# A change to a kernel

A Trainium2 kernel in Tile. Each change is traced through the code before it is run; then its result is given, and at the end why.

## The inputs

From the reference program:

~~~python
D_MODEL = 1024
BATCH = 1
SEQ = 256
DEPTH = 2
GRID_W = 64
CTX_LEN = 256
EPS = 1e-6
N_DIR = 2
D_CONV = D_MODEL // 4
D_MLSTM = D_MODEL // 2
D_LRU = D_MODEL // 4
D_MIX = D_CONV + D_MLSTM + D_LRU
CONV_WIDTH = 31
MLSTM_HEADS = 4
MLSTM_HD = D_MLSTM // MLSTM_HEADS
MLSTM_CHUNK = 128
LRU_HEADS = 4
LRU_BW = D_LRU // LRU_HEADS
LRU_CONV_WIDTH = 4
LRU_C = 8.0
SPLITS = (D_CONV, D_CONV, D_MLSTM, D_MLSTM, D_MLSTM, D_MLSTM,
          N_DIR * MLSTM_HEADS, N_DIR * MLSTM_HEADS, D_LRU, D_LRU)
IN_COLS = sum(SPLITS)
N_GROUPS = 4
EXPERTS_PER_GROUP = 4
N_EXPERTS = N_GROUPS * EXPERTS_PER_GROUP
TOP_K = 2
D_EXPERT = 512
kernel_name = 'hybrid_conv_mlstm_rglru_hmoe_dit'
~~~

The reference program's inputs, by name, type and shape:

~~~text
x: float32 [1, 256, 1024]
c: float32 [1, 1024]
ctx: float32 [1, 256, 1024]
c_ctx: float32 [1024]
w_mod: float32 [2, 1024, 6144]
b_mod: float32 [2, 6144]
norm1_g: float32 [2, 1024]
norm2_g: float32 [2, 1024]
w_in: float32 [2, 1024, 3088]
conv_w: float32 [2, 31, 256]
conv_b: float32 [2, 256]
conv_ln_g: float32 [2, 256]
conv_ln_b: float32 [2, 256]
mlstm_b_i: float32 [2, 2, 4]
mlstm_b_f: float32 [2, 2, 4]
mlstm_norm_g: float32 [2, 512]
lru_conv_w: float32 [2, 2, 4, 256]
lru_conv_b: float32 [2, 2, 256]
lru_w_a: float32 [2, 2, 4, 64, 64]
lru_b_a: float32 [2, 2, 256]
lru_w_x: float32 [2, 2, 4, 64, 64]
lru_b_x: float32 [2, 2, 256]
lru_lambda: float32 [2, 2, 256]
w_out: float32 [2, 1024, 1024]
w_rg: float32 [2, 1024, 4]
b_rg: float32 [2, 4]
w_re: float32 [2, 1024, 16]
b_re: float32 [2, 16]
w_gate: float32 [2, 16, 1024, 512]
w_up: float32 [2, 16, 1024, 512]
w_down: float32 [2, 16, 512, 1024]
final_g: float32 [1024]
~~~

## The kernel

This version passes the check below. Parts that the changes do not touch are left out, as marked.

~~~python
from contextlib import ExitStack
import concourse.bass as bass
import concourse.tile as tile
from concourse import mybir
from concourse._compat import with_exitstack
F32 = mybir.dt.float32
F32R = mybir.dt.float32r
I32 = mybir.dt.int32
AF = mybir.ActivationFunctionType
OP = mybir.AluOpType
AX = mybir.AxisListType
P = 128
D = 1024
KC = 8
NE = 16
EPS = 1e-6
BIG = 1e30
DH = 128
NTAP = 31
C_IDENT, C_MB0, C_MB1, C_TRI0, C_TRI1, C_STRICT, C_IOTA = [128 * i for i in range(7)]
C_MISC = 128 * 7
# ... lines 22 to 27 stand in the diff
def hybrid_kernel(ctx, tc, x, c, cx, c_ctx, w_mod, b_mod, norm1_g, norm2_g, w_in, conv_w, conv_b, conv_ln_g,
                  conv_ln_b, mlstm_b_i, mlstm_b_f, mlstm_norm_g, lru_conv_w, lru_conv_b, lru_w_a, lru_b_a,
                  lru_w_x, lru_b_x, lru_lambda, w_out, w_rg, b_rg, w_re, b_re, w_gate, w_up, w_down, final_g,
                  consts, out, dbg=None):
    nc = tc.nc
    V, S, G, T = nc.vector, nc.scalar, nc.gpsimd, nc.tensor
    keep = ctx.enter_context(tc.tile_pool(name="keep", bufs=1))
    ring = ctx.enter_context(tc.tile_pool(name="ring", bufs=RING))
    dram = ctx.enter_context(tc.tile_pool(name="dram", bufs=1, space=bass.MemoryType.DRAM))
    box = {}
    def show(name, ap):
        if dbg is not None and name in dbg:
            nc.sync.dma_start(dbg[name], ap)
    Yd = dram.tile([NE, P, D], F32, name="Yd", tag="Yd")
    cnt = [0]
    def bank(shape=(P, 512)):
        cnt[0] += 1
        return box["ps"].tile(list(shape), F32, tag="ps", name=f"ps{cnt[0]}", bufs=box["nps"])
    def kt(shape, dt=F32, name=None, tag=None, bufs=1):
        return keep.tile(list(shape), dt, name=name, tag=tag or name, bufs=bufs)
    blob = kt([P, NCONST], name="blob")
    nc.scalar.dma_start(blob[:, 0:P], consts[:, 0:P])
    ident = blob[:, C_IDENT:C_IDENT + P]
    maskb = [blob[:, C_MB0:C_MB0 + P], blob[:, C_MB1:C_MB1 + P]]
    tri = [blob[:, C_TRI0:C_TRI0 + P], blob[:, C_TRI1:C_TRI1 + P]]
    strict = blob[:, C_STRICT:C_STRICT + P]
    iota1 = blob[:, C_IOTA:C_IOTA + P]
    ebase = blob[:, C_MISC:C_MISC + 16]
# ... lines 56 to 61 stand in the diff
        t = (pool or keep).tile([P, 2, D], F32, name=name, tag=tag, bufs=1)
        nc.sync.dma_start(t, halves(a))
        return t
    def pair(tag, name, dt=F32):
        return [kt([P, 4, 512], dt, name=f"{name}{h}", tag=f"{tag}{h}") for h in "ab"]
    ones = kt([P, P], name="ones")
    V.memset(ones, 1.0)
# ... lines 69 to 72 left out
    groups = [
        [("c", rows(c, "o (k p) -> (o k) p", p=P)), ("cc", rows(c_ctx, "(k p) -> k p", p=P))],
# ... lines 75 to 83 left out
    rtall = kt([P, 4, P], name="rtall", tag="uLa")
    rts = []
    for gi, grp in enumerate(groups):
# ... lines 87 to 93 left out
        rts.append((rt, o))
        if gi == 1:
            nc.scalar.dma_start(blob[:, P:], consts[:, P:])
    def columns(gi):
        rt, o = rts[gi]
        pc = kt([P, o], name=f"pc{gi}")
        ps = bank()
        T.transpose(ps[:, :o], rt[:o, :], ident[:o, :o])
        V.tensor_copy(pc, ps[:, :o])
        for name, _ in groups[gi]:
            _, o0, n = col[name]
            col[name] = pc[:, o0:o0 + n]
    cS = kt([P, KC, 32], name="cS")
    V.memset(cS, 0.0)
    cwh = kt([P, 2 * NTAP * 2], name="cwh")
    halfs = {n: kt([P, w], name=f"h_{n}") for n, w in (("lg", 4), ("lb", 4), ("ba", 8), ("bx", 8))}
    scol = kt([P, 8], name="scol")
    snh = kt([P, 8], name="snh")
    def first_columns():
        columns(0)
        S.activation(cS[:, :, 0], col["c"], AF.Silu)
        S.activation(cS[:, :, 1], col["cc"], AF.Silu)
    def other_columns():
# ... lines 117 to 122 left out
        lsp = kt([P, 8], name="lsp")
        lt = kt([P, 8], name="lt")
# ... lines 125 to 127 left out
        S.activation(lsp, lsp, AF.Ln, bias=onec)
        V.tensor_tensor(lsp, lsp, lt, op=OP.add)
        V.tensor_scalar(scol, lsp, -4.0, None, op0=OP.mult)
        V.tensor_scalar(snh, lsp, 2.0, None, op0=OP.mult)
# ... lines 132 to 150 left out
    def split(eng, hi, lo, raw):
        S.copy(hi, raw)
        eng.tensor_tensor(lo, raw, hi.bitcast(F32), op=OP.subtract)
    def wsplit(w, a):
# ... lines 155 to 157 left out
        for hf in range(2):
            sl = slice(4 * hf, 4 * hf + 4)
# ... lines 160 to 164 left out
        ps = bank()
        for hf in range(2):
# ... lines 167 to 171 left out
        mp = tmp.tile([P, 512], F32, tag="t2", name=f"mp{l}_{q}")
# ... lines 173 to 181 left out
        V.tensor_tensor(mc, mc, b.unsqueeze(2).to_broadcast([P, 4, 2]), op=OP.add)
# ... lines 183 to 188 left out
    def gate_rows(l, ch, pool, tag, ms, bufs=1):
        g = {}
        for m in ms:
            t = pool.tile([P, D], F32, tag=tag, name=f"gr{l}_{ch}_{m}", bufs=bufs)
            for hf in range(2):
                ps = bank()
                for f in range(4):
                    k = 8 * ch + 4 * hf + f
                    T.transpose(ps[:, f * P:f * P + P], modc[l][:, k, m:m + 1].to_broadcast([P, P]), ident)
                S.copy(t[:, hf * 512:hf * 512 + 512], ps)
            g[m] = t
        return g
# ... lines 201 to 213 left out
    def norm_T(xs, m, l, sc, ch, dst, lo, c0, perm, tmp):
        for kp in range(4):
# ... lines 216 to 226 left out
                raw = tmp.tile([P, 2, 256], F32, "t2", f"un{cnt[0]}")
            for kk in range(2):
# ... lines 229 to 234 left out
                if kk == 0:
                    S.activation(o, src, AF.Identity, bias=modc[l][:, 8 * ch + k, m:m + 1],
                                 scale=sc[l][:, k, m:m + 1])
# ... lines 238 to 243 left out
        ps = bank()
# ... lines 245 to 250 left out
        sb = tmp.tile([P, 512], F32, tag="t2", name=f"{name}s")
# ... lines 252 to 258 left out
    def mixer(l, hs, fill):
        last = l == 1
# ... lines 261 to 263 left out
        with tc.tile_pool(name=f"mx{l}", bufs=1, reuse_waits="tile") as mx, \
                tc.tile_pool(name=f"mp{l}", bufs=1, space=bass.MemoryType.PSUM, reuse_waits="tile") as mps:
            box["ps"], box["nps"] = mps, 8
            NB = {"t2": 4, "t4": 4, "q4": 6, "sm": 4}
            class tmp:
                @staticmethod
                def tile(shape, dt, tag, name, bufs=None):
                    return mx.tile(list(shape), dt, tag=tag, name=name, bufs=bufs or NB[tag])
            def t4(name, shape):
                return tmp.tile(shape, F32, "t4", f"{name}{l}")
            def q4(name, shape):
                return tmp.tile(shape, F32, "q4", f"{name}{l}")
            def t2(name, shape=(P, 512)):
                return tmp.tile(shape, F32, "t2", f"{name}{l}")
            def sm(name, shape, dt=F32, tag=None):
# ... lines 279 to 286 left out
            if l == 0:
                first_columns()
                mp0 = mod_mm(0, 0, tmp)
                hs = [hload(x, "xl", "hl"), hload(cx, "xc", "B", mx)]
# ... lines 291 to 410 left out
            def lru_taps(ch):
                lr[ch] = xc, th, aa, ti = [q4(f"lr{j}{ch}", [P, 2, 512]) for j in range(4)]
                for d in range(2):
                    ix = (l * 2 + d) * 2 + ch
                    xo = xc[:, d, :].rearrange("p (s t) -> p s t", s=2)
                    for j in range(4):
                        jj = ((l * 2 + d) * 4 + j) * 2 + ch
                        wcol = col["lcw"][:, jj:jj + 1]
                        s0 = j if d == 0 else 6 - j
# ... lines 420 to 424 left out
            def lru_scan(ch):
                xc, th, aa, ti = lr[ch]
# ... lines 427 to 509 left out
                STs[i] = tmp.tile([P, 4, P], F32, "st", f"st{l}_{i}", 2)
# ... lines 511 to 518 left out
            def chunk_a(n):
# ... lines 520 to 522 left out
                for d in range(2):
# ... lines 524 to 534 left out
                    if n < 3:
# ... lines 536 to 542 left out
                        pk = bank([P, 4, P])
                        for hd in range(4):
                            T.transpose(pk[:, hd, :], kT[:, hd, i * P:i * P + P], ident)
                        for hd in range(4):
                            S.activation(kw[:, hd, :], pk[:, hd, :], AF.Copy, scale=nx[:, 8 + hd:9 + hd])
                    if outp:
                        X = X2_[:, d]
                        V.tensor_tensor(X, pM, a4.unsqueeze(2).to_broadcast([P, 4, P]), op=OP.subtract)
                        V.tensor_tensor(X, X, maskb[d][:, None, :].to_broadcast([P, 4, P]), op=OP.max)
                        S.activation(X, X, AF.Exp, scale=-1.0)
                        if n > 0:
                            qs = qs2[:, d]
                            for hd in range(4):
                                S.activation(qs[:, hd, :], pM[:, hd, :], AF.Exp, scale=-1.0,
                                             bias=mbc[d][:, hd:hd + 1])
                            G.tensor_tensor(qs, qs, qT[:, :, i * P:i * P + P], op=OP.mult)
                        V.tensor_tensor(X, X, STs[i], op=OP.mult)
                    ch_[n, d] = (i, outp, nx, kw, X, qs)
                    mbc[d] = nx[:, 4:8]
            def chunk_b(n):
                for d in range(2):
                    i, outp, nx, kw, X, qs = ch_[n, d]
                    Cd = Cs[d]
                    if outp:
                        dn = tmp.tile([P, 8], F32, "dn", f"dn{l}_{n}_{d}", 4)
                        nums = []
                        for hp in range(2):
                            pN = bank([P, 2, 129])
                            for hh in range(2):
                                hd = 2 * hp + hh
                                T.matmul(pN[:, hh, :], X[:, hd, :], va[:, i, hd, :], start=True, stop=(n == 0))
                                if n > 0:
                                    T.matmul(pN[:, hh, :], qs[:, hd, :], Cd[:, hd, :], start=False, stop=True)
                            V.tensor_copy(dn[:, 2 * hp:2 * hp + 2], pN[:, :, 128])
                            nums.append(pN)
                    if n < 3:
                        for hp in range(2):
                            pC = bank([P, 2, 129])
                            for hh in range(2):
                                hd = 2 * hp + hh
                                T.matmul(pC[:, hh, :], kw[:, hd, :], va[:, i, hd, :], start=True, stop=True)
# ... lines 584 to 590 left out
                    if outp:
# ... lines 592 to 594 left out
                        for hd in range(4):
                            src = nums[hd // 2][:, hd % 2, 0:P]
                            o = hacc[:, i, hd * P:hd * P + P]
                            if i not in seen:
                                S.activation(o, src, AF.Copy, scale=dn[:, hd:hd + 1])
                            else:
                                V.scalar_tensor_tensor(o, src, dn[:, hd:hd + 1], o, op0=OP.mult, op1=OP.add)
                        seen.add(i)
            if l == 0:
                z = q4("zero", [P, D])
                G.memset(z, 0.0)
                for e in range(0, NE, 2):
                    for ee in range(2):
                        nc.sync.dma_start(Yd[e + ee, 64:P, :], z[64 * ee:64 * ee + 64, :])
            wvs = [wsplit(w_in[l], 1536 + 256 * hp) for hp in range(2)]
            def v_tile(i):
                ps = znat(wvs, i)
                S.copy(va[:, i, :, 0:P], ps.rearrange("p (h e) -> p h e", h=4))
            sts = (0, 1) if last else (2, 3, 0, 1)
            if not last:
                st_tile(2)
                st_tile(3)
            chunk_a(0)
# ... lines 618 to 629 left out
            xnat = t4("xnat", [P, nto, 256])
            bst = sm("bst", [P, 4, 6])
            bag = sm("bag", [P, 4, 4])
            def ln_in():
                for i in range(nto):
                    ps = bank([P, 2, P])
                    for ch in range(2):
                        T.transpose(ps[:, ch, :], acc[:, ch].rearrange("p s t -> p (s t)")[:, i * P:i * P + P], ident)
# ... lines 638 to 641 left out
                    G.tensor_tensor(bag[:, i, 3:4], bag[:, i, 2:3], mhalf[:, 0:1], op=OP.pow)
                    V.tensor_scalar(xnat[:, i, :], flat, bag[:, i, 0:1], bag[:, i, 3:4], op0=OP.subtract, op1=OP.mult)
            def unperm(t, *src):
                if last:
# ... lines 646 to 648 left out
            def ln_out():
                for ch in range(2):
                    ps = bank()
                    for i in range(nto):
                        T.transpose(ps[:, i * P:i * P + P], xnat[:, i, ch * P:ch * P + P], ident)
                    ci = slice(2 * l + ch, 2 * l + ch + 1)
                    y, th = t2(f"y{ch}"), t2(f"th{ch}")
                    S.activation(th[:, :NO], ps[:, :NO], AF.Tanh, scale=halfs["lg"][:, ci], bias=halfs["lb"][:, ci])
                    S.activation(y[:, :NO], ps[:, :NO], AF.Identity, scale=halfs["lg"][:, ci], bias=halfs["lb"][:, ci])
                    m = t2(f"mc{ch}")
                    o, a, b = unperm(m[:, :NO], th[:, :NO], y[:, :NO])
                    V.scalar_tensor_tensor(o, a, 1.0, b, op0=OP.add, op1=OP.mult)
                    split(V, mixOh[:, ch, :], mixOl[:, ch, :], m[:, :NO])
            wgl = wsplit(w_in[l], 2832)
            mixOh = sm("mixOh", [P, 4, NO], F32R, tag="B")
            mixOl = sm("mixOl", [P, 4, NO], F32R)
            def lru_gate(ch):
                ps = zT(wgl, ch * P, NO)
                g1, g2 = t2(f"g1{ch}"), t2(f"g2{ch}")
                S.copy(g1[:, :NO], ps[:, :NO])
                G.tensor_tensor(g2[:, :NO], g1[:, :NO], g1[:, :NO], op=OP.mult)
                G.tensor_tensor(g2[:, :NO], g2[:, :NO], g1[:, :NO], op=OP.mult)
                V.scalar_tensor_tensor(g2[:, :NO], g2[:, :NO], 0.044715, g1[:, :NO], op0=OP.mult, op1=OP.add)
                S.activation(g2[:, :NO], g2[:, :NO], AF.Tanh, scale=0.7978845608028654)
                V.scalar_tensor_tensor(g1[:, :NO], g2[:, :NO], 1.0, g1[:, :NO], op0=OP.add, op1=OP.mult)
                m = t2(f"ml{ch}")
                o, a, b = unperm(m[:, :NO], rh[:, ch, :], g1[:, :NO])
                V.scalar_tensor_tensor(o, a, 0.5, b, op0=OP.mult, op1=OP.mult)
                split(V, mixOh[:, 2 + ch, :], mixOl[:, 2 + ch, :], m[:, :NO])
# ... lines 678 to 702 left out
            def fin_b(i):
# ... lines 704 to 706 left out
                if last:
# ... lines 708 to 710 left out
                    for hd in range(4):
                        split(V, hi[:, hd], lo[:, hd], src[:, hd])
                else:
                    split(V, mixM[0][:, i], mixM[1][:, i], ps)
            chunk_b(3)
            mixM = [None, None]
            if last:
                mixM[0] = sm("mixMh", [P, 4, NO], F32R, tag="C")
                mixM[1] = sm("mixMl", [P, 4, NO], F32R)
            else:
                mixM[0] = sm("mixMh", [P, nto, 4, P], F32R, tag="C")
                mixM[1] = kt([P, nto, 4, P], F32R, name=f"mixMl{l}", tag="hl")
            ot = (0, 1) if last else (2, 3, 0, 1)
            for n, i in enumerate(ot):
# ... lines 725 to 733 left out
            gr = gate_rows(l, 2, mx, "q4", (0,) if last else (0, 1), NB["q4"])
            wo = {}
            sq = sm("sq", [P, 2, 2, 4])
            box["r"] = {}
            kord = (0, 1, 6, 7, 2, 3, 4, 5)
            def MX(p, k, i):
                if 2 <= k < 6:
                    return mixM[p][:, k - 2, i * P:i * P + P] if last else mixM[p][:, i, k - 2, :]
                return (mixOh, mixOl)[p][:, k % 4, i * P:i * P + P]
            def w_o(qd, ip):
# ... lines 744 to 746 left out
                ps = bank([P, 2, 256])
                for i in range(2):
                    j = 0
                    for a, p in ((hi, 0), (lo, 0), (hi, 1)):
                        for k in kord:
                            T.matmul(ps[:, i, :], MX(p, k, 2 * ip + i), a[:, k, :], start=(j == 0),
                                     stop=(j == 3 * KC - 1))
                            j += 1
                yt = t2(f"yt{qd}{ip}", (P, 2, 256))
                V.tensor_tensor(yt, ps, gr[ip][:, None, 256 * qd:256 * qd + 256].to_broadcast([P, 2, 256]),
                                op=OP.mult)
                hv = hs[ip][:, :, 256 * qd:256 * qd + 256]
                (V if qd == 3 else G).tensor_tensor(hv, hv, yt, op=OP.add)
                for i in range(2):
                    S.activation(yt[:, i, :], hv[:, i, :], AF.Square, accum_out=sq[:, ip, i, qd:qd + 1])
                if qd == 3:
                    box["r"][ip] = rstd_of(None, kt([P, 3, 2], name=f"sq{l}{ip}", tag=f"sq{ip}"), None, sq[:, ip])
            if last:
                hs = [hs[0]]
                for qd in range(4):
                    w_o(qd, 0)
            else:
                hs = [hload(x, "hl", "uLa"), hload(cx, "hc", "uLb")]
                for qd, ip in ((0, 1), (1, 1), (0, 0), (1, 0), (2, 1), (2, 0), (3, 1), (3, 0)):
                    w_o(qd, ip)
            for m, h in enumerate(hs):
                show(f"h{m}_a{l}", h)
        return hs
    def moe(l, hs, fill):
        last = l == 1
        NT = 2 if last else 4
# ... lines 778 to 785 stand in the diff
                @staticmethod
                def tile(shape, dt, tag, name, bufs=None):
                    return mo.tile(list(shape), dt, tag=tag, name=name, bufs=bufs or NB[tag])
            ne = [-1]
            slots = ["m"] * RING2[l] + (["hl", "uTa", "uTb"], ["uLa", "uLb", "uTa", "uTb"])[l]
            n_r = 6 * (OVER + 1) % (len(slots) + RING)
            assert n_r <= RING
            slots = ["r"] * n_r + slots + ["r"] * (RING - n_r)
            def ewt(src, shape):
# ... lines 795 to 799 left out
                elif kind == "m":
                    t = mo.tile(list(shape), F32, tag="w2", name=f"w{wn[0]}", bufs=RING2[l])
                else:
                    t = kt(shape, name=f"w{wn[0]}", tag=kind)
                nc.sync.dma_start(t, src)
                return t
            def pump(n=1):
                for _ in range(n):
                    late = box.pop("late", None)
                    if fill:
                        box["late"] = fill.pop(0)(tmp)
                    if late:
                        late()
            if not last:
                vh = mt("vh", [P, NT, D], F32R)
            pump(2)
            vT = pair("uT", f"vT{l}")
            xs4 = mt("xs4", [P, NT, D], tag="vh" if last else "vl")
            for mm in range(NT // 2 - 1, -1, -1):
                xs = norm_nat(hs[mm], [xs4[:, 2 * mm + i] for i in range(2)], box["r"][mm])
                norm_T(xs, mm, l, s2, 3, vT, None, 256 * mm, False, tmp)
            rs = thin1(box["wr"], [vT], NT, tmp, f"r{l}")
            pl = thin2(rs, NT)
            pump(3)
            lg = mt("lg", [P, NT, 20])
            V.tensor_reduce(lg, pl[:, :, 0:20, :], axis=AX.X, op=OP.add)
            V.tensor_tensor(lg, lg, brt[l][:, None, :].to_broadcast([P, NT, 20]), op=OP.add)
            d4 = desc4[:, None, :].to_broadcast([P, NT, 4])
            def bc(t, n=4):
                return t.unsqueeze(2).to_broadcast([P, NT, n])
            m4 = [mt(f"m4_{j}", [P, NT, 4]) for j in range(6)]
            m1 = [mt(f"m1_{j}", [P, NT]) for j in range(8)]
            def first_max(src, oh, mx_):
                V.tensor_reduce(mx_, src, axis=AX.X, op=OP.max)
                V.tensor_tensor(oh, src, bc(mx_), op=OP.is_ge)
                V.tensor_tensor(oh, oh, d4, op=OP.mult)
                V.tensor_reduce(m1[7], oh, axis=AX.X, op=OP.max)
                V.tensor_tensor(oh, oh, bc(m1[7]), op=OP.is_equal)
            ohg, oh1, oh2, el, eg, el2 = m4
            first_max(lg[:, :, 0:4], ohg, m1[0])
            V.tensor_tensor(eg, lg[:, :, 0:4], bc(m1[0]), op=OP.subtract)
            S.activation(eg, eg, AF.Exp)
            V.tensor_reduce(m1[1], eg, axis=AX.X, op=OP.add)
            e16 = mt("e16", [P, NT, 4, 4])
            V.tensor_tensor(e16, lg[:, :, 4:20].rearrange("p i (g j) -> p i g j", g=4),
                            ohg.unsqueeze(3).to_broadcast([P, NT, 4, 4]), op=OP.mult)
            V.tensor_reduce(el, e16.rearrange("p i g j -> p i j g"), axis=AX.X, op=OP.add)
# ... lines 847 to 849 left out
            A1, A2, AA = [mt(n, [P, NT, 4, 4]) for n in ("A1", "A2", "AA")]
            def spread(A, oh):
                V.tensor_tensor(A, ohg.unsqueeze(3).to_broadcast([P, NT, 4, 4]),
                                oh[:, :, None, :].to_broadcast([P, NT, 4, 4]), op=OP.mult)
            V.tensor_tensor(el, oh1, oh2, op=OP.add)
            spread(AA, el)
            AA = AA.rearrange("p i g j -> p i (g j)")
# ... lines 857 to 860 left out
            st = {}
            def onehot(pr):
                P2 = tmp.tile([P, NT, 256], F32R, "t4", f"P2_{l}_{pr}")
                for j in range(2):
                    e = ORDER[2 * pr + j]
                    for i in range(NT):
                        V.tensor_scalar(P2[:, i, j * P:j * P + P], iota1, pm1[:, i, e:e + 1], None, op0=OP.is_equal)
                XT = tmp.tile([P, KC, 256], F32, "t8", f"XT{l}_{pr}")
                st[pr] = XT, P2
            def gather(pr, cp):
                XT, P2 = st[pr]
                ps = bank([P, 2, 256])
                for cc in range(2):
                    k = 2 * cp + cc
                    n = 0
                    for i in range(NT):
                        for v in (vh, vl):
                            T.matmul(ps[:, cc, :], v[:, i, k * P:k * P + P], P2[:, i, :], start=(n == 0),
                                     stop=(n == 2 * NT - 1))
                            n += 1
                if cp % 2 == 0:
                    S.copy(XT[:, 2 * cp:2 * cp + 2, :], ps)
                else:
                    V.tensor_copy(XT[:, 2 * cp:2 * cp + 2, :], ps)
            def gather0():
                XT, P2 = st[0]
                pss = [bank([P, 2, 256]) for _ in range(4)]
                for n, v in enumerate((vh, vl)):
                    for cp in range(4):
                        for cc in range(2):
                            k = 2 * cp + cc
                            for i in range(NT):
                                T.matmul(pss[cp][:, cc, :], v[:, i, k * P:k * P + P], P2[:, i, :],
                                         start=(n == 0 and i == 0 and cc == 0),
                                         stop=(n == 1 and i == NT - 1 and cc == 1))
                        if n == 1:
                            (V.tensor_copy, S.copy)[cp % 2](XT[:, 2 * cp:2 * cp + 2, :], pss[cp])
            run = mt("run", [P, NT, NE])
            pos = mt("pos", [P, NT, NE])
# ... lines 900 to 902 left out
            V.tensor_copy(pos[:, 0, :], pp[:, 0, 0, :])
            V.tensor_tensor(pos[:, 1:, :], run[:, 0:NT - 1, :], pp[:, 0, 1:, :], op=OP.add)
            pm1 = mt("pm1", [P, NT, NE])
            V.scalar_tensor_tensor(pm1, pos, 1.0, AA, op0=OP.add, op1=OP.mult)
            onehot(0)
            if last:
                vh = mt("vh", [P, NT, D], F32R)
            vl = mt("vl", [P, NT, D], F32R)
            for i in range(NT):
                for hf in range(2):
                    ps = bank()
                    for f in range(4):
                        T.transpose(ps[:, f * P:f * P + P], vT[hf][:, f, i * P:i * P + P], ident)
                    sl = slice(512 * hf, 512 * hf + 512)
                    S.copy(vh[:, i, sl], ps)
                    V.tensor_tensor(vl[:, i, sl], ps, vh[:, i, sl].bitcast(F32), op=OP.subtract)
            gather0()
            cnti = mt("cnti", [P, NE + 1], I32)
            cntf = mt("cntf", [P, NE + 1])
            V.tensor_copy(cntf[:, 0:NE], run[:, NT - 1, :])
            V.tensor_reduce(cntf[:, NE:NE + 1], cntf[:, 0:NE], axis=AX.X, op=OP.max)
            V.tensor_copy(cnti, cntf)
            V.tensor_tensor(m1[4], m1[3], m1[2], op=OP.subtract)
            S.activation(m1[4], m1[4], AF.Exp)
            V.tensor_scalar(m1[5], m1[4], 1.0, None, op0=OP.add)
            V.tensor_tensor(m1[5], m1[5], m1[1], op=OP.mult)
            w1 = m1[6]
            V.reciprocal(w1, m1[5])
            w2 = m1[5]
            V.tensor_tensor(w2, w1, m1[4], op=OP.mult)
# ... lines 933 to 964 stand in the diff
                while len(wt) < min(6 * NE, 6 * done + len(slots) - less):
                    x, j = divmod(len(wt), 6)
                    e = ORDER[x]
                    if j < 4:
                        w, hf = (w_gate, w_up)[j % 2], j // 2
                        src = w[l, e, 512 * hf:512 * hf + 512, :].rearrange("(k p) f -> p k f", p=P)
                        wt.append(ewt(src, [P, 4, 512]))
                    else:
                        hf = j - 4
                        src = w_down[l, e, 256 * hf:256 * hf + 256, :].rearrange("(k p) f -> p k f", p=P)
                        wt.append(ewt(src, [P, 2, D]))
            def load_w(x):
                g0, u0, g1, u1, d0, d1 = wt[6 * x:6 * x + 6]
# ... lines 978 to 994 stand in the diff
                for f in range(4):
                    T.transpose(pt[:, f, :], gs[:, f * P:f * P + P], ident)
                sg = tmp.tile([P, 4, 64], F32, "sg", f"sg{l}_{x}_{b}", 2)
                hT = tmp.tile([P, 4, 64], F32, "hT", f"hT{l}_{x}_{b}", 3)
                S.activation(sg, pt[:, :, 0:64], AF.Silu)
                V.tensor_tensor(hT, sg, pt[:, :, 64:128], op=OP.mult)
                return hT
            def down(b, hT, ps, ws):
                w, q = (64, 512) if b == 0 else (32, 256)
                o0 = 256 if b == 2 else 0
                for k in range(4):
                    if b == 0:
                        hk = hT[:, k, :]
                    else:
                        hk = hT[:, 2 * (b - 1) + k % 2, 32 * (k // 2):32 * (k // 2) + 32]
# ... lines 1010 to 1018 stand in the diff
                else:
                    V.tensor_copy(Y, ps)
                    for c in range(2):
                        s0 = 64 + 32 * c
                        nc.scalar.dma_start(Yd[e, s0:s0 + 32, :].rearrange("s (h f) -> h s f", f=256),
                                            Y[:, 256 * c:256 * c + 256], cond=(n_s > s0))
            def overflow():
                n_any = nc.values_load(cnti[0:1, NE:NE + 1], min_val=0, max_val=NTOK)
                with tc.If(n_any > P):
# ... lines 1028 to 1034 stand in the diff
                            src = w[l][bass.ds(ei, 1), a:b, :].rearrange("o (k p) f -> p (o k) f", p=P)
                            wn[0] += 1
                            t = ring.tile(shape, F32, tag="w", name=f"w{wn[0]}")
                            nc.sync.dma_start(t, src)
                            return t
                        g = [lw(w_gate, 512 * q, 512 * q + 512, [P, 4, 512]) for q in range(2)]
                        u = [lw(w_up, 512 * q, 512 * q + 512, [P, 4, 512]) for q in range(2)]
                        dn = [lw(w_down, 256 * q, 256 * q + 256, [P, 2, D]) for q in range(2)]
                        for i in range(NT):
                            for hf in range(2):
                                vn = tmp.tile([P, 512], F32, "t2", f"vn{i}{hf}")
                                sl = slice(512 * hf, 512 * hf + 512)
                                V.tensor_tensor(vn, vh[:, i, sl].bitcast(F32), vl[:, i, sl].bitcast(F32), op=OP.add)
                                ps = bank([P, 4, P])
                                for f in range(4):
                                    T.transpose(ps[:, f, :], vn[:, f * P:f * P + P], ident)
                                V.tensor_copy(vT[:, 4 * hf:4 * hf + 4, :], ps)
                            pgu = [bank(), bank()]
                            for w, ps in zip((g, u), pgu):
                                for k in range(KC):
                                    T.matmul(ps, vT[:, k, :], w[k // 4][:, k % 4, :], start=(k == 0),
                                             stop=(k == KC - 1))
                            fh = mo.tile([P, 512], F32, tag="t2", name=f"fh{i}", bufs=3)
# ... lines 1058 to 1060 left out
                            pt = bank()
                            for f in range(4):
                                T.transpose(pt[:, f * P:f * P + P], fh[:, f * P:f * P + P], ident)
                            ht = mo.tile([P, 512], F32, tag="t2", name=f"ft{i}", bufs=3)
                            V.tensor_copy(ht, pt)
                            hh = hs[i // 2][:, i % 2, :]
                            for hf in range(2):
                                py = bank()
                                for k in range(4):
                                    T.matmul(py, ht[:, k * P:k * P + P], dn[k // 2][:, k % 2, 512 * hf:512 * hf + 512],
                                             start=(k == 0), stop=(k == 3))
                                yt = mo.tile([P, 512], F32, tag="t2", name=f"fy{i}{hf}", bufs=3)
                                sl = slice(512 * hf, 512 * hf + 512)
                                V.tensor_tensor(yt, py, gr[i // 2][:, sl], op=OP.mult)
# ... lines 1075 to 1080 stand in the diff
            n_next = count(0)
            ahead(0)
            for x in range(NE):
                e = ORDER[x]
                ws = load_w(x)
                pr = x // 2 + 1
                more = pr < NE // 2
# ... lines 1088 to 1103 stand in the diff
                hB = act(x, 1, gb)
                if more:
# ... lines 1106 to 1149 stand in the diff
                    ss = tmp.tile([P, 4], F32, "sm", f"fs{i}")
                    S.activation(xn[:, i, :], hs[0][:, i, :], AF.Square, accum_out=ss[:, 0:1])
                    V.tensor_scalar(ss[:, 1:2], ss[:, 0:1], 1.0 / D, EPS, op0=OP.mult, op1=OP.add)
                    G.tensor_tensor(ss[:, 2:3], ss[:, 1:2], mhalf[:, 0:1], op=OP.pow)
                    r = ss[:, 2:3]
                    V.scalar_tensor_tensor(xn[:, i, :], hs[0][:, i, :], r, fg, op0=OP.mult, op1=OP.mult)
                    nc.sync.dma_start(halves(out)[:, i, :], xn[:, i, :])
        return hs
# ... lines 1158 to 1165 left out
    with tc.manual_schedule(engines={mybir.EngineType.PE}):
        hs = mixer(0, None, mods[0][4:])
        hs = moe(0, hs, mods[1][:4])
        hs = mixer(1, hs, mods[1][4:])
        moe(1, hs, [])
# ... lines 1171 to 1175 left out
def _constants():
    import numpy as np
    i = np.arange(128)
    s, t = i[:, None], i[None, :]
    a = np.zeros((128, NCONST), np.float32)
    a[:, C_IDENT:C_IDENT + 128] = s == t
    a[:, C_MB0:C_MB0 + 128] = np.where(t >= s, 0.0, BIG)
    a[:, C_MB1:C_MB1 + 128] = np.where(t <= s, 0.0, BIG)
    a[:, C_TRI0:C_TRI0 + 128] = s <= t
    a[:, C_TRI1:C_TRI1 + 128] = s >= t
# ... lines 1186 to 1194 stand in the diff
    import concourse.bacc as _bacc
    import concourse.tile as _tile
    from concourse import mybir as _mybir
    from concourse.bass_utils import run_bass_kernel_spmd as _run
    nc = _bacc.Bacc("TRN2", target_bir_lowering=False, num_devices=1)
    arrays, args = {}, []
    for name in _INS + ['consts']:
        a = _constants() if name == 'consts' else _np.ascontiguousarray(inputs[name])
        arrays[f"in_{name}_dram"] = a
        args.append(nc.dram_tensor(f"in_{name}_dram", a.shape, _mybir.dt.from_np(a.dtype), kind="ExternalInput").ap())
    for i, (shape, dtype) in enumerate(_OUTS):
        dt = _mybir.dt.from_np(_np.dtype(dtype))
        args.append(nc.dram_tensor(f"out_{i}_dram", shape, dt, kind="ExternalOutput").ap())
# ... lines 1208 to 1212 left out
~~~

## The check

Each version is built for the chip and then run in the instruction-level simulator with its race detector on. The run must end, and the outputs must be finite and agree with the reference within bounds. A version can fail by a data race, a semaphore race, a deadlock, NaN or inf, wrong values, a read of memory that it has not written, or a refusal by the build. The simulator fills memory that was never written with NaN and refuses most reads of bytes that still belong to an earlier tile. Tile gives a tile its slot at its first write; tiles of one tag take their slots in the order in which the code first writes them, while other ready work may be reordered; a deadlock over slots is found when the kernel is built.

## Change 1, to the kernel above

~~~diff
--- before.py
+++ after.py
@@ -22,6 +22,7 @@
 NCONST = C_MISC + 32
 RING = 7
 OVER = 2
+NPE = 2
 RING2 = (2, 4)
 ORDER = [4 * g + j for j in range(4) for g in (0, 2, 1, 3)]
 @with_exitstack
@@ -56,6 +57,7 @@
     desc4 = blob[:, C_MISC + 16:C_MISC + 20]
     mhalf = blob[:, C_MISC + 20:C_MISC + 24]
     onec = blob[:, C_MISC + 24:C_MISC + 25]
+    slotc = [blob[:, C_MISC + 25 + h:C_MISC + 26 + h] for h in range(2)]
     def halves(a):
         return a[0].rearrange("(i p) d -> p i d", p=P)
     def hload(a, name, tag, pool=None):
@@ -778,8 +780,10 @@
         NTOK = NT * P
         with tc.tile_pool(name=f"mo{l}", bufs=1, reuse_waits="tile") as mo, \
                 tc.tile_pool(name=f"op{l}", bufs=1, space=bass.MemoryType.PSUM, reuse_waits="tile") as ops:
-            box["ps"], box["nps"] = ops, 6
-            NB = {"t2": 3, "t4": 2, "gr": NT // 2, "sm": 4, "t8": 2}
+            box["ps"], box["nps"] = ops, 5 if last else 6
+            NB = {"t2": 3, "t4": 2, "gr": NT // 2, "sm": 4, "t8": 2, "Y": 2 if last else 3, "Yp": 2}
+            yp = "Yp" if last else "t4"
+            pec = range(0 if last else NE - NPE, NE)
             def mt(name, shape, dt=F32, tag=None, bufs=1):
                 return mo.tile(list(shape), dt, name=f"{name}{l}", tag=tag or name, bufs=bufs)
             class tmp:
@@ -933,32 +937,39 @@
             spread(A1, oh1)
             spread(A2, oh2)
             A1, A2 = (a.rearrange("p i g j -> p i (g j)") for a in (A1, A2))
-            fits = mt("fits", [P, NT, NE])
-            V.tensor_scalar(fits, pos, float(P) - 0.5, None, op0=OP.is_lt)
-            row = mt("row", [P, NT, NE])
-            V.tensor_tensor(row, pos, fits, op=OP.mult)
-            V.tensor_tensor(row, row, ebase[:, None, :].to_broadcast([P, NT, NE]), op=OP.add)
-            rowf = mt("rowf", [P, 2, NT])
-            rowi = mt("rowi", [P, 2, NT], I32)
-            wsel = mt("wsel", [P, 2, NT])
             Wt = mt("Wt", [P, NT, NE])
             wtmp = mt("wtmp", [P, NT, NE])
-            for cc, (A, w) in enumerate(((A1, w1), (A2, w2))):
-                V.tensor_tensor(wtmp, A, row, op=OP.mult)
-                V.tensor_reduce(rowf[:, cc, :], wtmp, axis=AX.X, op=OP.add)
-                V.tensor_tensor(wtmp, A, bc(w, NE), op=OP.mult)
-                if cc == 0:
-                    V.tensor_copy(Wt, wtmp)
-                else:
-                    V.tensor_tensor(Wt, Wt, wtmp, op=OP.add)
-                V.tensor_tensor(wtmp, wtmp, fits, op=OP.mult)
-                V.tensor_reduce(wsel[:, cc, :], wtmp, axis=AX.X, op=OP.add)
-            V.tensor_copy(rowi, rowf)
+            V.tensor_tensor(Wt, A1, bc(w1, NE), op=OP.mult)
+            V.tensor_tensor(wtmp, A2, bc(w2, NE), op=OP.mult)
+            V.tensor_tensor(Wt, Wt, wtmp, op=OP.add)
+            if not last:
+                fits = mt("fits", [P, NT, NE])
+                V.tensor_scalar(fits, pos, float(P) - 0.5, None, op0=OP.is_lt)
+                for x in pec:
+                    V.memset(fits[:, :, ORDER[x]:ORDER[x] + 1], 0.0)
+                row = mt("row", [P, NT, NE])
+                V.tensor_tensor(row, pos, fits, op=OP.mult)
+                V.tensor_tensor(row, row, ebase[:, None, :].to_broadcast([P, NT, NE]), op=OP.add)
+                rowf = mt("rowf", [P, 2, NT])
+                rowi = mt("rowi", [P, 2, NT], I32)
+                wsel = mt("wsel", [P, 2, NT])
+                V.tensor_tensor(fits, fits, Wt, op=OP.mult)
+                for cc, A in enumerate((A1, A2)):
+                    V.tensor_tensor(wtmp, A, row, op=OP.mult)
+                    V.tensor_reduce(rowf[:, cc, :], wtmp, axis=AX.X, op=OP.add)
+                    V.tensor_tensor(wtmp, A, fits, op=OP.mult)
+                    V.tensor_reduce(wsel[:, cc, :], wtmp, axis=AX.X, op=OP.add)
+                V.tensor_copy(rowi, rowf)
             show(f"Wt{l}", Wt)
             show(f"pm1{l}", pm1)
             X2 = ops.tile([P, 512], F32, name=f"X2_{l}", tag="X2")
             Y2 = ops.tile([P, 512], F32, name=f"Y2_{l}", tag="Y2")
-            for t in (X2, Y2):
+            Wc = mt("Wc", [P, NE, 2])
+            V.memset(Wc, 1.0)
+            Z = [Y2]
+            if last:
+                Z.append(ops.tile([P, 512], F32, name="Y3", tag="Y3"))
+            for t in [X2] + Z:
                 V.memset(t, 0.0)
             wt = []
             def ahead(done, less=0):
@@ -978,17 +989,20 @@
                 return [g0, g1, u0, u1, d0, d1]
             def gu(x, b, ps, ws):
                 XT = st[x // 2][0]
-                c0 = (x % 2) * P + (0, 64, 96)[b]
-                w, q = (64, 512) if b == 0 else (32, 256)
+                c0 = (x % 2) * P + (0, 64, 96, 64)[b]
+                w, q = (64, 512) if b in (0, 3) else (32, 256)
                 o0 = 256 if b == 2 else 0
                 for k in range(KC):
                     for t in range(P // w):
-                        g, f0 = (t, 0) if b == 0 else (t // 2, 256 * (t % 2))
+                        g, f0 = (t, 0) if b in (0, 3) else (t // 2, 256 * (t % 2))
                         T.matmul(ps[w * t:w * t + w, o0:o0 + q], XT[:, k, c0:c0 + w],
                                  ws[2 * g + k // 4][:, k % 4, f0:f0 + q], start=(k == 0), stop=(k == KC - 1))
             def evac(x, b, ps):
                 gs = tmp.tile([P, 512], F32, "t2", f"gs{l}_{x}_{b}")
-                S.copy(gs, ps)
+                if x in pec:
+                    S.activation(gs, ps, AF.Copy, scale=Wc[:, x, b // 3:b // 3 + 1])
+                else:
+                    S.copy(gs, ps)
                 return gs
             def act(x, b, gs):
                 pt = bank([P, 4, P])
@@ -1010,9 +1024,52 @@
                     for t in range(P // w):
                         T.matmul(ps[w * t:w * t + w, o0:o0 + q], hk, ws[4 + k // 2][:, k % 2, q * t:q * t + q],
                                  start=(k == 0), stop=(k == 3))
+            pt_ = {}
+            def prep(x):
+                e = ORDER[x]
+                pT = bank()
+                for i in range(NT):
+                    T.transpose(pT[:, i * P:i * P + P], pm1[:, i, e:e + 1].to_broadcast([P, P]), ident)
+                pw = pT[:, NT * P:NT * P + 2] if last else bank((P, 2))
+                P2 = st[x // 2][1]
+                for b in range(2):
+                    c0 = (x % 2) * P + 64 * b
+                    for i in range(NT):
+                        T.matmul(pw[64:128, b:b + 1], P2[:, i, c0:c0 + 64].bitcast(F32), Wt[:, i, e:e + 1],
+                                 start=(i == 0), stop=(i == NT - 1))
+                PT = tmp.tile([P, 2, NT * P], F32R, "PT" if last else "t8", f"PT{l}_{x}", 2)
+                V.tensor_copy(Wc[64:128, x, :], pw[64:128, 0:2])
+                for h in range(2):
+                    V.tensor_scalar(PT[:, h], pT[:, 0:NT * P], slotc[h], None, op0=OP.is_equal)
+                pt_[x] = PT
+            def down_w(b, hT, ws):
+                for k in range(4):
+                    for h in range(2):
+                        r0 = 64 * (h ^ b)
+                        T.matmul(Z[h][r0:r0 + 64, :], hT[:, k, :], ws[4 + k // 2][:, k % 2, 512 * h:512 * h + 512],
+                                 start=(k == 0), stop=(k == 3))
+            def spread_y(x):
+                ys = {}
+                for m in range(NT // 2):
+                    for h in range(2):
+                        t = tmp.tile([P, 512], F32, "Y", f"yt{l}_{x}_{m}{h}")
+                        y2 = tmp.tile([P, 2, 512], F32R, yp, f"y2{l}_{x}_{m}{h}")
+                        V.tensor_tensor(t, Z[h], gr[m][:, 512 * h:512 * h + 512], op=OP.mult)
+                        split(V, y2[:, 0], y2[:, 1], t)
+                        ys[m, h] = y2
+                pt_[x] = pt_[x], ys
+            def to_tokens(x, dst):
+                PT, ys = pt_.pop(x)
+                for i in range(NT):
+                    for h in range(2):
+                        ps = bank()
+                        for j in range(2):
+                            T.matmul(ps, PT[:, h, i * P:i * P + P], ys[i // 2, h][:, j], start=(j == 0), stop=(j == 1))
+                        sl = slice(512 * h, 512 * h + 512)
+                        V.tensor_tensor(dst[i // 2][:, i % 2, sl], hs[i // 2][:, i % 2, sl], ps, op=OP.add)
             def store(x, b, ps, n_s):
                 e = ORDER[x]
-                Y = tmp.tile([P, 512], F32, "Y", f"Y{l}_{x}_{b}", 3)
+                Y = tmp.tile([P, 512], F32, "Y", f"Y{l}_{x}_{b}")
                 if b == 0:
                     S.copy(Y, ps)
                     nc.scalar.dma_start(Yd[e, 0:64, :].rearrange("s (h f) -> h s f", f=512), Y)
@@ -1028,7 +1085,7 @@
                     cw = mt("cw", [P, NT, NE + 1])
                     cw2 = mt("cw2", [P, NT, NE])
                     V.memset(cw, 0.0)
-                    vT = tmp.tile([P, KC, P], F32, "t4", f"vTo{l}")
+                    vT = tmp.tile([P, KC, P], F32, yp, f"vTo{l}")
                     V.scalar_tensor_tensor(cw[:, :, 0:NE], pm1, float(P) + 0.5, Wt, op0=OP.is_gt, op1=OP.mult)
                     with tc.For_i(0, NE, 1) as ei:
                         def lw(w, a, b, shape):
@@ -1075,6 +1132,25 @@
                                 V.tensor_tensor(hh[:, sl], hh[:, sl], yt, op=OP.add)
                         V.tensor_copy(cw2, cw[:, :, 1:NE + 1])
                         V.tensor_copy(cw[:, :, 0:NE], cw2)
+            def take(n):
+                Yf = Yd.rearrange("e s d -> (e s) d")
+                for mm in range(2):
+                    ya = mt(f"ya{mm}", [P, 2, 2, D], tag=("vh", "vl")[mm])
+                    for i in range(2):
+                        ti = 2 * mm + i
+                        h, y = hs[mm][:, i, :], ya[:, i]
+                        for cc in range(2):
+                            G.indirect_dma_start(out=y[:, cc, :], out_offset=None, in_=Yf,
+                                                 in_offset=bass.IndirectOffsetOnAxis(ap=rowi[:, cc, ti:ti + 1],
+                                                                                     axis=0),
+                                                 bounds_check=NE * P - 1, oob_is_err=False)
+                        S.activation(y[:, 0, :], y[:, 0, :], AF.Copy, scale=wsel[:, 0, ti:ti + 1])
+                        for hf in range(2):
+                            sl = slice(512 * hf, 512 * hf + 512)
+                            V.scalar_tensor_tensor(y[:, 0, sl], y[:, 1, sl], wsel[:, 1, ti:ti + 1], y[:, 0, sl],
+                                                   op0=OP.mult, op1=OP.add)
+                            V.tensor_tensor(y[:, 0, sl], y[:, 0, sl], gr[mm][:, sl], op=OP.mult)
+                            G.tensor_tensor(h[:, sl], h[:, sl], y[:, 0, sl], op=OP.add)
             def count(x):
                 e = ORDER[x]
                 return T.value_load(cnti[0:1, e:e + 1], min_val=0, max_val=NTOK)
@@ -1088,16 +1164,32 @@
                 if more and x % 2 == 0:
                     onehot(pr)
                 n_e = n_next
-                n_s = nc.values_load(cnti[0:1, e:e + 1], engines=(mybir.EngineType.Activation,), min_val=0,
-                                     max_val=NTOK)
+                wide = x in pec
+                if not wide:
+                    n_s = nc.values_load(cnti[0:1, e:e + 1], engines=(mybir.EngineType.Activation,), min_val=0,
+                                         max_val=NTOK)
+                elif not last:
+                    if x == pec[0]:
+                        take(pec[0])
+                    Z[1:] = [bank()]
+                    V.memset(Z[1], 0.0)
                 pa = bank()
                 gu(x, 0, pa, ws)
+                if wide:
+                    prep(x)
                 ga = evac(x, 0, pa)
                 with tc.If(n_e > 64):
-                    gu(x, 1, X2, ws)
-                    with tc.If(n_e > 96):
-                        gu(x, 2, X2, ws)
-                gb = evac(x, 1, X2)
+                    if wide:
+                        gu(x, 3, X2, ws)
+                    else:
+                        gu(x, 1, X2, ws)
+                        with tc.If(n_e > 96):
+                            gu(x, 2, X2, ws)
+                gb = evac(x, 3 if wide else 1, X2)
+                if last and x == 0:
+                    gr = gate_rows(l, 5, mo, "gr", (0,), 1)
+                if x - 1 in pec:
+                    to_tokens(x - 1, hs)
                 if more:
                     gather(pr, 2 * (x % 2))
                 hA = act(x, 0, ga)
@@ -1106,44 +1198,33 @@
                     gather(pr, 2 * (x % 2) + 1)
                 if x + 1 < NE:
                     n_next = count(x + 1)
-                py = bank()
-                down(0, hA, py, ws)
-                store(x, 0, py, n_s)
-                with tc.If(n_e > 64):
-                    down(1, hB, Y2, ws)
-                    with tc.If(n_e > 96):
-                        down(2, hB, Y2, ws)
-                store(x, 1, Y2, n_s)
+                if wide:
+                    down_w(0, hA, ws)
+                    with tc.If(n_e > 64):
+                        down_w(1, hB, ws)
+                    spread_y(x)
+                else:
+                    py = bank()
+                    down(0, hA, py, ws)
+                    store(x, 0, py, n_s)
+                    with tc.If(n_e > 64):
+                        down(1, hB, Y2, ws)
+                        with tc.If(n_e > 96):
+                            down(2, hB, Y2, ws)
+                    store(x, 1, Y2, n_s)
                 ahead(x + 1, RING if x == OVER else 0)
                 if x == OVER:
-                    gr = gate_rows(l, 5, mo, "gr", (0,) if last else (0, 1), NT // 2)
+                    if not last:
+                        gr = gate_rows(l, 5, mo, "gr", (0, 1), NT // 2)
                     overflow()
                     ahead(x + 1)
-            Yf = Yd.rearrange("e s d -> (e s) d")
-            ys = []
-            for i in range(NT):
-                y = tmp.tile([P, 2, D], F32, "t8", f"yl{l}_{i}") if i < 2 else \
-                    kt([P, 2, D], name=f"yl{l}_{i}", tag=f"uT{'ab'[i - 2]}")
-                ys.append(y)
-                for cc in range(2):
-                    G.indirect_dma_start(out=y[:, cc, :], out_offset=None, in_=Yf,
-                                         in_offset=bass.IndirectOffsetOnAxis(ap=rowi[:, cc, i:i + 1], axis=0),
-                                         bounds_check=NE * P - 1, oob_is_err=False)
             hn = [hs[0]] if last else [kt([P, 2, D], name="hn", tag="hl"), hs[1]]
-            for i in range(NT):
-                h, y = hs[i // 2][:, i % 2, :], ys[i]
-                S.activation(y[:, 0, :], y[:, 0, :], AF.Copy, scale=wsel[:, 0, i:i + 1])
-                for hf in range(2):
-                    sl = slice(512 * hf, 512 * hf + 512)
-                    V.scalar_tensor_tensor(y[:, 0, sl], y[:, 1, sl], wsel[:, 1, i:i + 1], y[:, 0, sl],
-                                           op0=OP.mult, op1=OP.add)
-                    V.tensor_tensor(y[:, 0, sl], y[:, 0, sl], gr[i // 2][:, sl], op=OP.mult)
-                    (V if i < 2 else G).tensor_tensor(hn[i // 2][:, i % 2, sl], h[:, sl], y[:, 0, sl], op=OP.add)
+            to_tokens(NE - 1, hn)
             hs = hn
             for mm, h in enumerate(hs):
                 show(f"h{mm}_b{l}", h)
             if last:
-                fg = tmp.tile([P, D], F32, "t4", "fg")
+                fg = tmp.tile([P, D], F32, yp, "fg")
                 nc.gpsimd.dma_start(fg, final_g.partition_broadcast(P))
                 xn = tmp.tile([P, 2, D], F32, "t8", "xn")
                 for i in range(2):
@@ -1186,9 +1267,12 @@
     a[:, C_STRICT:C_STRICT + 128] = s < t
     a[:, C_IOTA:C_IOTA + 128] = t + 1
     a[:, C_MISC:C_MISC + 16] = 128 * np.arange(16)[None, :]
+    a[:, [C_MISC + e for e in ORDER[NE - NPE:]]] = 128 * ORDER[0]
     a[:, C_MISC + 16:C_MISC + 20] = [4, 3, 2, 1]
     a[:, C_MISC + 20:C_MISC + 24] = -0.5
     a[:, C_MISC + 24] = 1.0
+    a[:, C_MISC + 25] = i + 1
+    a[:, C_MISC + 26] = (i + 64) % 128 + 1
     return a
 def kernel(**inputs):
     import numpy as _np
~~~

### Trace

1. The hunks, in order.
 - Constants: `NPE = 2`; `slotc` reads blob columns C_MISC+25 and +26, which `_constants` fills.
 - `moe` head: `nps` is 5 when last, otherwise 6. `NB` gains "Y" and "Yp": 2. `yp` is "Yp" when last, otherwise "t4". `pec` is 0..15 when last, otherwise 14..15.
 - Routing: `Wt` is formed first; `fits`, `row`, `rowf`, `rowi` and `wsel` exist only in layer 0. New `Wc`; `Z` is `[Y2]`, plus `Y3` when last.
 - `gu` and `evac` gain block 3 and a scale.
 - New `prep` (PT), `down_w` (Z), `spread_y` (t, y2), `to_tokens` (ps banks, hs).
 - `overflow`: `vTo` moves from tag "t4" to `yp`.
 - New `take` (tags vh and vl); the loop gains wide branches; the tail shrinks.
 - `fg` uses `yp`; `_constants` changes `ebase` and adds two columns.

2. PSUM. Layer 0 has 6 "ps" slots plus X2 and Y2, which is 8. Layer 1 has 5 plus X2, Y2 and Y3, which is 8. The Trainium skill gives 8 banks of 2 KiB per partition, so both fit. In layer 1 `pw = pT[:, 256:258]` lies in the bank of the transposes. Its first matmul with `start=(i == 0)` clears written bits, not data, and nothing accumulates onto the transposed columns afterwards. Groups b=0 and b=1 run one after the other in separate columns, so the sums stand.

3. Weights. `pw[64:128, b]` sums P2 (slots 64b to 64b+63) against `Wt`. In `gu` with b in (0, 3), w is 64 and t=1 is the up projection, in rows 64 to 127. `evac` scales by `Wc[:, x, b // 3]`: rows 0 to 63 keep the 1.0 of `V.memset(Wc, 1.0)` and the up rows take the token weight. silu(gate)·up·weight is right, and every row of `Wc` has a writer before its read.

4. PT against Z. `pT` holds pm1 = (pos + 1)·AA broadcast on all partitions. `slotc[0]` is p+1, and `slotc[1]` is (p+64)%128+1. `down_w` puts block b of half h at `64 * (h ^ b)`: for h=1, slots 0..63 lie on partitions 64..127, where `slotc[1]` gives 1..64. These match. If n_e is at most 64, the other half holds finite old values; no token has those slots, so PT is 0 there, and Z was set to zero at first.

5. `rowi` for wide experts in layer 0. `ORDER[14]` is 7 and `ORDER[15]` is 15. Their `fits` is 0, so row is `ebase`, changed to 128·ORDER[0] = 0. Row 0 of Yd belongs to expert 0, whose slots 0..63 are always stored by `store(x, 0, ...)`. `wsel` is 0 there, so a finite value times 0 is added. This closes. `wsel` elsewhere is A·Wt·fits, equal to w1 or w2 where `fits` is 1, because A1 and A2 are one-hot on different experts.

6. `take` at x=14 writes `ya` over tags vh and vl. The last readers are `gather(7, ...)` at x=12 and 13, earlier in code. [P,2,2,D] has the 16 KiB per partition of [P,4,D]. Yd is a tile, so the stores of x=0..13 order before the indirect reads.

7. Slots of "t4" in layer 0. At x=14 `spread_y` writes four `y2` tiles into two slots, with P2_7 still to be read by `prep(15)`. Is this a cycle? y2(m0,h0) takes the slot of P2_6. y2(m0,h1) needs P2_7 released, which needs `prep(15)`; on PE that comes after `down_w(14)` and before `to_tokens(14)` and reads no y2. Then `to_tokens(14)` i=0 and i=1 read both m=0 tiles, and m=1 takes their slots before i=2. PE can go on in code order. Whether an If on PE alone holds back other engines is not printed. No cycle follows from these lines.

8. `vTo` in layer 0 at x=2. "t4" then holds P2_1 (last read by `gather` at x=1; `prep` does not run for x<14) and P2_2. P2_1 is released, so `vTo` takes its slot. This closes.

9. "Yp" in layer 1, two slots from `NB`, first trips. With NT=2, `range(NT // 2)` is m=0 only, so `spread_y(x)` writes two y2 tiles: both slots. At x=0 they fill slots 0 and 1. At x=1, `to_tokens(0)` runs earlier in the trip than `spread_y(1)`, so both slots are free for it. Likewise `to_tokens(1)` precedes `spread_y(2)` at x=2. In a middle trip such as x=8 and at the last trip the same alternation holds; `to_tokens(NE - 1, hn)` frees both before `fg`.

10. The exception is x = OVER = 2. The code order there is: `to_tokens(1, hs)`, `down_w(2)`, `spread_y(2)`, `ahead`, `overflow()`. After `spread_y(2)` both slots hold y2(2) with h=0 and h=1. Their only readers on PE are in `to_tokens(2, hs)`, written at x=3 under `if x - 1 in pec`. `overflow()` makes `vT = tmp.tile([P, KC, P], F32, yp, ...)`, the third live tile of a tag with two slots. Its first write is `V.tensor_copy(vT[:, 4 * hf:4 * hf + 4, :], ps)` inside the For_i inside the If.

11. Could `to_tokens(2)` be moved ahead of it? The body runs under `tc.manual_schedule(engines={mybir.EngineType.PE})`, so PE keeps its written order. `overflow` has PE work (`T.transpose(ps[:, f, :], vn...)` and matmuls reading `vT`), and all of it is written before `gu(3, ...)` and `to_tokens(2)`. An If block is scheduled as one unit, so PE instructions from outside cannot be slipped into it. The chain is: the write of `vTo` waits for a y2(2) release; the release waits for the PE matmuls of `to_tokens(2)`; these wait behind the PE matmuls of `overflow`; those wait for the write of `vTo`. The cycle closes.

12. Does it depend on the data? Whether `n_any > P` is decided at run time, but the slot must be assigned when the block is built, so the cycle exists whatever the counts. Before the change `vTo` used "t4", where only P2 tiles competed; in layer 1 the move puts it among y2 tiles that outlive the overflow block.

13. Remaining places. `gr` for the last layer is built at x=0 before `spread_y(0)` reads it. `Z[1:] = [bank()]` in layer 0 is set to zero before `down_w`. `hs` additions from `overflow` and `to_tokens` commute and are ordered by Tile. None of these fails earlier.

14. Weighing. Numerics, PSUM and DRAM rows close. The "Yp" cycle at layer 1, x=2 follows from two slots, two live y2 tiles and the fixed PE order. The forecast is a slot deadlock, found when the kernel is built.

Verdict before the run: it deadlocks (chance of passing: 5 in 100).

### Result

The version deadlocked.

~~~text
DeadlockException: Deadlock detected!
Tile P2_1_3_10479 (needed by I-10480, InstTensorScalarPtr from kernel.py::871) is waiting for a slot of tag 't4' of pool 'mo1' (bufs=2); all of that tag's slots are held by P2_1_1_9698, P2_1_2_10003.
Tile w254_10467 (needed by I-10468, InstDMACopy from kernel.py::808) is waiting for a slot of tag 'w2' of pool 'mo1' (bufs=4); all of that tag's slots are held by w233_9846, w234_9848, w235_9850, w236_9991.
Tile w258_10475 (needed by I-10476, InstDMACopy from kernel.py::808) is waiting for a slot of tag 'uLa' of pool 'keep' (bufs=1); all of that tag's slots are held by w237_9993.
Tile w259_10477 (needed by I-10478, InstDMACopy from kernel.py::808) is waiting for a slot of tag 'uLb' of pool 'keep' (bufs=1); all of that tag's slots are held by w238_9995.
Tile w260_10624 (needed by I-10625, InstDMACopy from kernel.py::808) is waiting for a slot of tag 'uTa' of pool 'keep' (bufs=1); all of that tag's slots are held by w239_9997.
Tile w261_10626 (needed by I-10627, InstDMACopy from kernel.py::808) is waiting for a slot of tag 'uTb' of pool 'keep' (bufs=1); all of that tag's slots are held by w240_9999.
Tile vTo1_10166 (needed by I-10162, BassTileConditionalBlock from kernel.py::1084) is waiting for a slot of tag 'Yp' of pool 'mo1' (bufs=2); all of that tag's slots are held by y21_2_00_10139, y21_2_01_10144.
If the tiles on a line above must be live at the same time, raise bufs= for their tag or give some of them another tag.
  line 1292, in kernel: with _tile.TileContext(nc) as tc:
~~~

## Trying a fix

Steps 10 and 11 hold: `vTo1_10166` waits for `Yp` of `mo1` (bufs=2), filled by `y21_2_00_10139` and `y21_2_01_10144`. A repair must write `vTo` before those tiles. Moving `spread_y` past `overflow()` does so, whereas `bufs=3` costs SBUF.

~~~diff
--- before.py
+++ after.py
@@ -1203,5 +1203,4 @@
                     with tc.If(n_e > 64):
                         down_w(1, hB, ws)
-                    spread_y(x)
                 else:
                     py = bank()
@@ -1219,4 +1218,6 @@
                     overflow()
                     ahead(x + 1)
+                if wide:
+                    spread_y(x)
             hn = [hs[0]] if last else [kt([P, 2, D], name="hn", tag="hl"), hs[1]]
             to_tokens(NE - 1, hn)
~~~

At x=2 `to_tokens(1, hs)` has freed both "Yp" slots, so `vTo` takes one; y2(2) takes the other and then the slot that `vTo` leaves. `Z` keeps its values, since `overflow` uses `bank()` tiles and `down_w(3)` comes later. No space is added, and `ahead` shares no tag with `spread_y`. The risk is a second fault that the deadlock hid, in later trips, the tail or the numerics; passing is likelier than not. Chance of passing: 77 in 100.

The patched version passed the check.

The run confirms that the build finds slots in both layers; the patched version was not run on a chip. The patch cures the fault and adds no space. "A repair must write `vTo` before those tiles" is too strong: a third "Yp" slot would also break the cycle if SBUF has room.

## Why change 1 failed

The rule is slot counting plus the fixed PE order, from the code and the message: a tile cannot wait for a slot whose release is PE work written behind PE work that needs the tile. Before the change `vTo` used "t4". There `P2_1` had its last reader in `gather` at x=1, since no `prep` existed, so a slot was free before the overflow block.

On a chip. The build stops while the instructions are being ordered, so no program exists and nothing reaches a chip.

The trace in hindsight. Steps 10 and 11 decided it, and both hold. Step 7's open doubt, the four layer-0 y2 tiles in two "t4" slots, is settled for the build: the patched version leaves those tags and counts alone and passes. The one-hot `A1` and `A2` of step 5 rest on left-out lines; the outputs of the patched version agree with the reference within bounds. No second fault showed.

To carry over. When a tile is added to a tag or moved to another, list the tiles of that tag that still have reads to come at its first write; if they fill every slot and each has a reader that comes later on an engine kept in written order, behind work there that needs the new tile, the build deadlocks.
